# Two-layer transformer trunk with convolution, pooling and top-k sparse attention

A Trainium2 kernel in raw Bass, and a series of changes to it. Each change is traced through the code, then its result is given.

The kernel runs a loop of two layers, each a feed-forward block, a mixing block with convolution, pooling and indexed attention, and a second feed-forward block, over 512 prompt tokens and 32 new tokens. Weights arrive in the three slots of `raw`; the scalar engine rounds them into `w_hi`, `pool` forms the remainder `w_lo`, and PE adds three partial products in PSUM. The vector engine does norms, residual sums and masks, and finds the top-k by rounds of `max` into `top8` and `match_replace`, on `work_p` for the prompt and `work_s` for the new tokens. Semaphores written by hand order everything: `tiles` counts finished PE tiles, `zeroed` counts start-up writes, and `topk` counts top-k steps, 96 plus 64 in each layer.

## The inputs

The reference program's inputs, by name, type and shape:

~~~text
x_prompt: float32 [1, 512, 1024]
x_sample: float32 [8, 4, 1024]
cache_k: float32 [2, 80, 128, 8, 64]
cache_v: float32 [2, 80, 128, 8, 64]
cache_kidx: float32 [2, 80, 128, 64]
state_conv: float32 [2, 8, 2, 256]
state_pool: float32 [2, 8, 15, 256]
page_table: int32 [8, 8]
norm_ffn1: float32 [2, 1024]
ffn1_gate: float32 [2, 1024, 2816]
ffn1_up: float32 [2, 1024, 2816]
ffn1_down: float32 [2, 2816, 1024]
norm_mix: float32 [2, 1024]
w_in: float32 [2, 1024, 3144]
conv_w: float32 [2, 3, 256]
pool_w: float32 [2, 4, 64, 64]
pool_scale: float32 [2, 256]
w_o: float32 [2, 1024, 1024]
norm_ffn2: float32 [2, 1024]
ffn2_gate: float32 [2, 1024, 2816]
ffn2_up: float32 [2, 1024, 2816]
ffn2_down: float32 [2, 2816, 1024]
rel_bias: float32 [32, 8]
norm_final: float32 [1024]
~~~

## The kernel

This version passes the check below. Parts that the changes do not touch are left out, as marked.

~~~python
from contextlib import ExitStack
import numpy as np
import concourse.bass as bass
from concourse import mybir
F32 = mybir.dt.float32
F32R = mybir.dt.float32r
I32 = mybir.dt.int32
ACT = mybir.ActivationFunctionType
ALU = mybir.AluOpType
ds = bass.ds
P = 128
D, SEQ, DEPTH, DB, DT, PAST, PAGE = 1024, 512, 2, 8, 4, 1024, 128
DFF, NH, HD, IH, ID = 2816, 8, 64, 8, 64
WC, WP, WA = 256, 256, 512
NPG = PAST // PAGE
TOK = SEQ + DB * DT
HT = TOK // 2
KC = D // P
FB = DFF // 256
EPS = 1e-6
TOPK_P, TOPK_S = 128, 256
LS = PAST + 8
LT = LS // 3
NEG = -1e30
TAKEN = -3e38
QB = SEQ // P
POOLW = (2, 4, 8, 16)
SCALE = HD ** -0.5
C_BG, C_CG, C_XIN, C_U, C_Q, C_K, C_V, C_QI, C_KI, D_IN = 0, 256, 512, 768, 1024, 1536, 2048, 2560, 3072, 3144
RAW_SLOTS, SPLIT_SLOTS = 3, 6
_CW = dict(ident=128, ones=128, causal=128, causal_new=8, row_of=256, head_of=128, own_query=64, own_batch=64,
# ... lines 32 to 36 left out
NCONST = _n
NTD, NTP = LS + DT - 1, SEQ + P - 1
# ... lines 39 to 63 left out
def bucket_one_hots():
    dist = np.concatenate([PAST + DT - 1 - np.arange(NTD), SEQ - 1 - np.arange(NTP)])
    n = np.maximum(dist, 0)
    nf = np.maximum(n, 1).astype(np.float32)
    large = 16 + (np.log(nf / 16) / np.float32(np.log(8.0)) * 16).astype(np.int32)
    b = np.where(n < 16, n, np.minimum(large, 31))
    return (np.arange(32)[:, None] == b[None, :]).astype(np.float32)
Z_TILES = ['KI', 'WI', 'QI0', 'QI1', 'QI2', 'QI3',
           'CG0', 'XIN0', 'BG0', 'U0', 'Q0', 'Q1', 'Q2', 'Q3', 'K0', 'K1', 'K2', 'K3',
           'V0', 'V1', 'V2', 'V3', 'CG1', 'XIN1', 'BG1', 'U1']
Z_NO = {n: i for i, n in enumerate(Z_TILES)}
MIX = ['STATS', 'ST'] + Z_TILES[:6] + ['WT'] + [f'IS{n}' for n in range(12)]
# ... lines 76 to 83 left out
MIX_NO = {n: i for i, n in enumerate(MIX)}
assert len(MIX_NO) == len(MIX)
T_FFN = 1 + 4 + 12 * (FB - 1) + 8
T_MIX = len(MIX)
T_LAYER = 2 * T_FFN + T_MIX
T_START = 5 + 3
U_FFN, U_MIX = 6 * FB, 36
U_LAYER = 2 * U_FFN + U_MIX
X_LAYER = 8 * FB * 2 + 8
X_START = 5
TOPK_STEPS = 16 * 6 + 32 * 2
POOL_CHAIN = 43
OUT_SMALL = 10
S_IN = 4 + 5 * DEPTH
def trunk(nc, a):
    ctx = ExitStack()
    with ctx:
        sem_n = [0]
        def sem(name):
            sem_n[0] += 1
            return ctx.enter_context(nc.semaphore(name))
        base = 16512
        place = [base]
        def region(nbytes):
            at = place[0]
            place[0] += (nbytes + 31) // 32 * 32
            assert place[0] <= 229368, place[0]
            return at
        def at(name, shape, offset, dt=F32):
            return nc.alloc_sbuf_tensor_at(name, shape, dt, offset=offset)
# ... lines 114 to 118 left out
        kpages = at("kpages", [P, NPG, WA], r_hhi)
        keysT = at("keysT", [P, 4, LS], r_hlo)
        strip = at("strip", [P, NH, SEQ], r_hhi)
        r_cat = region(KC * TOK * 4)
# ... lines 123 to 135 left out
        raw = at("raw", [P, RAW_SLOTS, 1024], r_raw)
        lg = at("lg", [P, 2, LS], r_raw)
        r_whi, r_wlo = region(SPLIT_SLOTS * 4096), region(SPLIT_SLOTS * 4096)
        w_hi = at("w_hi", [P, SPLIT_SLOTS, 1024], r_whi, F32R)
# ... lines 140 to 149 left out
        qT = at("qT", [P, 4, TOK], r_q)
        kidxT = at("kidxT", [ID, 2, LS], r_q)
        cz = at("cz", [P, 4, TOK], r_cz)
        ki = at("ki", [P, TOK], region(TOK * 4))
        wi = at("wi", [P, TOK], region(TOK * 4))
        NUX = 2 + SEQ + DB * 6
        ucx = at("ucx", [P, NUX], region(NUX * 4))
        NPX = 15 + SEQ + DB * 19
# ... lines 158 to 162 left out
        work_p = at("work_p", [P, P * (2 + 3 + 4)], region(P * 9 * 4))
        work_s = at("work_s", [32, LS], region(LS * 4))
        r_vn = region(5 * WA * 4)
        vn = at("vn", [P, 5, WA], r_vn)
        kipages = at("kipages", [P, 2, NPG, ID], r_vn)
        bias_s = at("bias_s", [P, LS], region(LS * 4))
        cst = at("cst", [P, NCONST], region(NCONST * 4))
        rstd = at("rstd", [P, TOK], r_pb)
# ... lines 171 to 176 left out
        qis = at("qis", [ID, DB, 32], region(1024))
        top8 = at("top8", [P, 3, 8], region(96))
        stat = at("stat", [P, 2, 8], region(64))
        sstat = at("sstat", [P, 2, 4], region(32))
# ... lines 181 to 189 left out
        C = lambda name, rows=P, n=None, off=0: cst[0:rows, CO[name] + off:CO[name] + off + (n or _CW[name])]
        ident = C('ident')
        halves = lambda ap: ap.rearrange("p (a b) -> p a b", a=2)
        WOFF = {1: 0, 2: 2 * P, 3: 5 * P}
        ps = ctx.enter_context(nc.psum_tensor("ps", [P, 8, 512], F32))
# ... lines 195 to 205 left out
        s_xrow = [sem("xrow0"), sem("xrow1")]
        zeroed, relx_done, tp_done = sem("zeroed"), sem("relx_done"), sem("tp_done")
        lv_done, st_loaded, pw_loaded, st_done = sem("lv_done"), sem("st_loaded"), sem("pw_loaded"), sem("st_done")
        z_done, wt_done, relu_done, iacc_done = sem("z_done"), sem("wt_done"), sem("relu_done"), sem("iacc_done")
        kidx_loaded = [sem("kidx_loaded0"), sem("kidx_loaded1")]
        kit_done, score_mm, srelu_done, sc_done = sem("kit_done"), sem("score_mm"), sem("srelu_done"), sem("sc_done")
        topk, masks_done = sem("topk_steps"), sem("masks_done")
        pool_chain = sem("pool_chain")
        ucx_done, d_done, qz_done = sem("ucx_done"), sem("d_done"), sem("qz_done")
# ... lines 215 to 229 left out
        def hold(eng, who, s, v):
            eng.wait_ge(s, v)
            eng.sem_inc(passed[who], 1)
        def unit0(l, ph):
            return l * U_LAYER + (0, U_FFN, U_FFN + U_MIX)[ph]
        def tile0(l, ph):
            return l * T_LAYER + T_START + (0, T_FFN, T_FFN + T_MIX)[ph]
        def x0(l, ph):
            return l * X_LAYER + X_START + (0, 8 * FB, 8 * FB + 8)[ph]
        def T(l, name):
            return tile0(l, 1) + MIX_NO[name] + 1
        def norm_no(l, ph):
            return l * 3 + ph
        TAIL = SEQ - 15
        NEWROWS = DB * DT
        rows_of = lambda t: P if t < 4 else NEWROWS
        CONV_TAPS, POOL_SC = 24, 30
# ... lines 247 to 249 left out
            def load(l, ph, i, c, dst, src):
                hold(sp, "sp", units_split, unit0(l, ph) + 6 * i + c + 1)
                sp.dma_start(dst, src).then_inc(loaded[c % 3], 16)
            def k_rows(c):
                return raw[:, c % 3, :].rearrange("p (k n) -> p k n", k=KC)
# ... lines 255 to 258 left out
                def gate_up(i, j, c0):
                    for n, w in enumerate((gate, gate, up, up)):
                        load(l, ph, j, c0 + n, k_rows(c0 + n), w[l, :, :, ds(i * 256 + P * (n % 2), P)])
                def down_rows(i, j, c0):
                    for m in range(2):
                        load(l, ph, j, c0 + m, raw[:, (c0 + m) % 3, :], down[l, ds(i * 256 + m * P, P), :])
# ... lines 265 to 298 left out
            def pages(l, b, pg0, n, dst, src, s):
                for pg in range(pg0, pg0 + n):
                    at_ = b * NPG + pg
                    page = sp.value_load(pt_sb[0:1, at_:at_ + 1], min_val=0, max_val=last_page)
                    sp.dma_start(dst[:, pg, :], src[l, page, :, :]).then_inc(s, 16)
# ... lines 304 to 318 left out
                def z_unit(n):
                    f0 = first_col[Z_TILES[n][:-1]] + P * int(Z_TILES[n][-1])
                    load(l, 1, 0, n + 2, k_rows(n + 2), w_in[l, :, :, f0:f0 + P])
# ... lines 322 to 332 left out
                def keys(b):
                    for hf in range(2):
                        hold(sp, "sp", tiles, T(l, f'KT{b - 1}_{2 * hf + 1}' if b else 'U1'))
                        pages(l, b, 4 * hf, 4, kpages, ck, k_loaded[hf])
# ... lines 337 to 383 left out
        def _(act):
            def raw_loads(l, ph, i, c):
                twice = 16 if c % 3 < 2 else 0
                before = (0, U_FFN, U_FFN + U_MIX)[ph] // 3
                return l * (16 * (U_LAYER // 3) + twice) + 32 * i + 16 * (before + c // 3 + 1) + (twice if ph else 0)
            def hi(l, ph, i, c, n=1024, slot_free=None):
                if slot_free is not None:
                    act.wait_ge(tiles, slot_free)
                act.wait_ge(loaded[c % 3], raw_loads(l, ph, i, c))
                act.activation(w_hi[:, c % 6, 0:n], raw[:, c % 3, 0:n], ACT.Copy).then_inc(units_hi, 1)
            def norm(stats_done, xready, early):
                for c in range(KC):
                    act.wait_ge(x_updates, xready - (KC - 1 - c if early else 0))
                    act.activation(sq[:, c, :], xT[:, c, :], ACT.Square).then_inc(sq_done, 1)
                act.wait_ge(tiles, stats_done)
                act.activation(halves(rstd[:, :]), pair(0), ACT.Sqrt, scale=1.0 / D, bias=epsb[:, 0:1]).then_inc(rt_done, 1)
            def split_h(l, ph):
                for c in range(KC):
                    act.wait_ge(normed_done, norm_no(l, ph) * KC + c + 1)
                    act.activation(h_hi[:, c, :], normed[:, c % 2, :], ACT.Copy,
                                   scale=lv[:, 8 * ph + c:8 * ph + c + 1]).then_inc(hhi_done, 1)
# ... lines 405 to 411 left out
                def silu_of(m, tile):
                    act.wait_ge(tiles, tile)
                    act.activation(halves(silu[:, m, :]), pair(m), ACT.Silu).then_inc(silu_done, 1)
                def act_high(i, down_done):
                    act.wait_ge(tiles, down_done)
                    for m in range(2):
                        act.wait_ge(gu_done, s0 + 2 * i + m + 1)
                        act.activation(act_hi[:, m, :], gated[:, m, :], ACT.Copy).then_inc(acthi_done, 1)
# ... lines 420 to 435 left out
            with act.Fori(0, DEPTH) as l:
# ... lines 437 to 449 left out
                def z(name):
                    act.wait_ge(tiles, T(l, name))
                    act.activation(halves(zdst[name]), pair((Z_NO[name] + 2) % 4), ACT.Copy).then_inc(z_done, 1)
                def hi_m(c):
                    prev = c - 6
                    name = ('KI' if prev < 2 else Z_TILES[max(prev - 2, 1)] if prev < 28 else f'WO{prev - 28}')
                    hi(l, 1, 0, c, slot_free=T(l, name))
                def z_with_hi(first, last, ahead=4):
                    for n in range(first, last):
                        if n + ahead < 6:
                            hi(l, 1, 0, n + ahead)
                        else:
                            hi_m(n + ahead)
                        z(Z_TILES[n])
# ... lines 464 to 466 left out
                for n in range(12):
                    L = (2 + n // 4) * P
# ... lines 469 to 473 left out
                for b in range(DB):
                    act.wait_ge(tiles, T(l, f'KIT{b}'))
                    if b >= 2:
                        hold(act, "act", score_mm, l * DB + b - 1)
                    act.activation(kidxT[:, b % 2, 0:PAST].rearrange("p (a b) -> p a b", a=2), pair(2 + b % 2, ID, 512), ACT.Copy).then_inc(kit_done, 1)
                    act.activation(kidxT[:, b % 2, PAST:PAST + DT], ki[0:ID, SEQ + DT * b:SEQ + DT * (b + 1)], ACT.Copy).then_inc(kit_done, 1)
                    if b == 4:
                        act.wait_ge(score_mm, l * DB + 4)
# ... lines 482 to 484 left out
                act.wait_ge(tiles, T(l, 'SC'))
                act.activation(work_s[:, :].rearrange("p (a b) -> p a b", a=3), ps[0:32, 4:7, 0:LT], ACT.Copy).then_inc(sc_done, 1)
                def tail_and_pooled(j):
                    act.wait_ge(tiles, T(l, f'TL{j}'))
                    act.activation(tail_st[:, j, :], ps[0:47, 0, 0:P], ACT.Copy).then_inc(tail_done, 1)
                    act.activation(conv_st[:, j, 0:P], ps[0:6 * DB, 1, 0:P], ACT.Copy).then_inc(tail_done, 1)
                    act.activation(conv_st[0:2, j, P:2 * P], ps[0:2, 1, P:2 * P], ACT.Copy).then_inc(tail_done, 1)
                    act.wait_ge(tiles, T(l, f'PM{j}'))
                    act.activation(halves(cat[:, 2 + j, :]), pair(1), ACT.Copy, scale=lv[:, POOL_SC + j:POOL_SC + j + 1]).then_inc(pm_done, 1)
# ... lines 494 to 516 left out
                for b in range(DB):
                    for j in range(4):
                        act.wait_ge(tiles, T(l, f'KT{b}_{j}'))
                        if j == 0 and b > 0:
                            hold(act, "act", logit_mm, l * DB + b)
                        act.activation(keysT[:, :, 256 * j:256 * j + 256],
                                       ps[:, 4 + 2 * (j % 2):6 + 2 * (j % 2), :].rearrange("p a (c n) -> p (a c) n", n=256),
                                       ACT.Copy).then_inc(keys_done, 1)
                    act.activation(keysT[:, :, PAST:PAST + DT], kT[:, :, SEQ + DT * b:SEQ + DT * (b + 1)], ACT.Copy).then_inc(keys_done, 1)
                    if b % 4 == 3:
                        act.wait_ge(logit_mm, l * DB + b + 1)
                        act.activation(lg[:, b // 4, :].rearrange("p (a b) -> p a b", a=3), ps[:, 0:3, 0:LT], ACT.Copy, scale=SCALE).then_inc(lg_done, 1)
                    if b == 3:
                        tail_and_pooled(1)
                for g in range(2):
                    act.wait_ge(slog_done, l * 4 + 2 * g + 2)
                    act.activation(lg[:, g, :], lg[:, g, :], ACT.Exp, bias=sstat[:, g, 1:2], accum_out=sstat[:, g, 2:3]).then_inc(sexp_done, 1)
                for n in range(18):
                    if n < 16:
                        L = (n // 4 + 1) * P
                        act.wait_ge(plog_done, l * 64 + 4 * n + 4)
                        for e in range(2):
                            act.activation(probs[:, n % 2, e, 0:L], probs[:, n % 2, e, 0:L], ACT.Exp,
                                           bias=stat[:, n % 2, 2 + e:3 + e], accum_out=stat[:, n % 2, 4 + e:5 + e]).then_inc(pexp_done, 1)
                    if n >= 2:
                        m = n - 2
                        act.wait_ge(tiles, T(l, f'PO{m}'))
                        act.activation(cat[:, 4 + m % 4, P * (m // 4):P * (m // 4) + P], ps[:, 6, 0:P], ACT.Copy).then_inc(po_done, 1)
                    if 1 <= n < 17:
                        L = ((n - 1) // 4 + 1) * P
                        act.wait_ge(tiles, T(l, f'PT{n - 1}'))
                        if n >= 2:
                            act.wait_ge(tiles, T(l, f'PO{n - 2}'))
                        act.activation(pTp[:, :, 0:L], pair(2, P, L), ACT.Copy).then_inc(ppt_done, 1)
                act.wait_ge(sout_done, l * 4 + 4)
                act.wait_ge(po_done, (l + 1) * 16)
                for c in range(KC):
                    act.activation(h_hi[:, c, :], cat[:, c, :], ACT.Copy).then_inc(cathi_done, 1)
                for n in range(8):
                    hi_m(28 + n)
                ffn(l, 1)
            norm(T_START + DEPTH * T_LAYER + 1, X_START + DEPTH * X_LAYER, early=False)
            for c in range(KC):
                act.wait_ge(normed_done, 3 * DEPTH * KC + c + 1)
                act.activation(sq[:, c, :], normed[:, c % 2, :], ACT.Copy, scale=vecs[:, DEPTH * 32 + c:DEPTH * 32 + c + 1]).then_inc(hhi_done, 1)
            for t in range(5):
                act.wait_ge(tiles, T_START + DEPTH * T_LAYER + 2 + t)
                if t >= 2:
                    act.wait_ge(s_y[t % 2], 16 * (t // 2))
                b0 = 2 * (t % 4)
                act.activation(yst[0:rows_of(t), t % 2, :].rearrange("p (a b) -> p a b", a=2), ps[0:rows_of(t), b0:b0 + 2, :], ACT.Copy).then_inc(y_done, 1)
        @block.gpsimd
        def _(pool):
            def lo(l, ph, i, c, n=1024):
                hold(pool, "pool", units_hi, unit0(l, ph) + 6 * i + c + 1)
                pool.tensor_tensor(w_lo[:, c % 6, 0:n], raw[:, c % 3, 0:n], w_hi[:, c % 6, 0:n].bitcast(F32), ALU.subtract).then_inc(units_split, 1)
            def ffn(l, ph):
                for c in range(4):
                    lo(l, ph, 0, c)
                with pool.Fori(0, FB - 1) as j:
                    for c in range(4, 10):
                        lo(l, ph, j, c)
                for c in range(U_FFN - 2, U_FFN):
                    lo(l, ph, 0, c)
            pool.memset(pw[:, :, :], 0.0).then_inc(zeroed, 1)
            pool.wait_ge(tiles, T_START)
            pool.sem_inc(units_split, RAW_SLOTS)
            with pool.Fori(0, DEPTH) as l:
                ffn(l, 0)
                steps = [0]
                def link(ins):
                    steps[0] += 1
                    ins.then_inc(pool_chain, 1)
                    hold(pool, "pool", pool_chain, l * POOL_CHAIN + steps[0])
                new = lambda t, w: t.rearrange("p (b s) -> p b s", s=w)
                ucx_new, ext_new = new(ucx[:, 2 + SEQ:NUX], 6), new(pb[0][:, 15 + SEQ:NPX], 19)
                def conv_products(j):
                    hold(pool, "pool", z_done, l * 26 + (10, 26)[j])
                    hold(pool, "pool", st_done, l + 1)
                    if j == 1:
                        hold(pool, "pool", tiles, T(l, 'TL0'))
                    link(pool.memset(ucx[:, 0:2], 0.0))
                    link(pool.tensor_copy(ucx_new[:, :, 0:2], new(states[:, j, 120:136], 2)))
                    link(pool.tensor_tensor(ucx[:, 2:2 + SEQ], cz[:, 0, 0:SEQ], cz[:, 1, 0:SEQ], ALU.mult))
                    pool.tensor_tensor(ucx_new[:, :, 2:6], new(cz[:, 0, SEQ:TOK], DT), new(cz[:, 1, SEQ:TOK], DT), ALU.mult).then_inc(ucx_done, 1)
                    hold(pool, "pool", ucx_done, l * 2 + j + 1)
                def conv_sum(j):
                    hold(pool, "pool", s_scr, 16)
                    n = NUX - 2
                    t0, t1 = (t[:, 0:n] for t in conv_t)
                    tap = lambda q: lv[:, CONV_TAPS + 2 * q + j:CONV_TAPS + 2 * q + j + 1]
                    link(pool.tensor_scalar(t0, ucx[:, 0:n], tap(0), None, ALU.mult))
                    link(pool.tensor_scalar(t1, ucx[:, 1:n + 1], tap(1), None, ALU.mult))
                    link(pool.tensor_tensor(t0, t0, t1, ALU.add))
                    link(pool.tensor_scalar(t1, ucx[:, 2:n + 2], tap(2), None, ALU.mult))
                    link(pool.tensor_tensor(t0, t0, t1, ALU.add))
                    link(pool.tensor_tensor(cat[:, j, 0:SEQ], t0[:, 0:SEQ], cz[:, 2, 0:SEQ], ALU.mult))
                    link(pool.tensor_tensor(new(cat[:, j, SEQ:TOK], DT), new(conv_t[0][:, SEQ + 2:NUX], 6)[:, :, 0:DT],
                                            new(cz[:, 2, SEQ:TOK], DT), ALU.mult))
                def windows(j):
                    u, (e, s, w) = cz[:, 3, :], pb
                    link(pool.memset(e[:, 0:15], 0.0))
                    link(pool.tensor_copy(ext_new[:, :, 0:15], new(states[:, j, 0:120], 15)))
                    link(pool.tensor_copy(e[:, 15:15 + SEQ], u[:, 0:SEQ]))
                    link(pool.tensor_copy(ext_new[:, :, 15:19], new(u[:, SEQ:TOK], DT)))
                    link(pool.tensor_tensor(s[:, 1:NPX], e[:, 1:NPX], e[:, 0:NPX - 1], ALU.add))
                    if j == 0:
                        link(pool.tensor_tensor(w[64:P, 3:NPX], s[64:P, 3:NPX], s[64:P, 1:NPX - 2], ALU.add))
                    else:
                        link(pool.tensor_tensor(w[:, 3:NPX], s[:, 3:NPX], s[:, 1:NPX - 2], ALU.add))
                        link(pool.tensor_tensor(s[:, 7:NPX], w[:, 7:NPX], w[:, 3:NPX - 4], ALU.add))
                        link(pool.tensor_tensor(w[64:P, 15:NPX], s[64:P, 15:NPX], s[64:P, 7:NPX - 8], ALU.add))
                    link(pool.tensor_copy(w[0:64, 15:NPX], s[0:64, 15:NPX]))
                def pool_diff(j):
                    u, (d, m, w) = cz[:, 3, :], pb
                    link(pool.tensor_scalar(m[:, 15:NPX], w[:, 15:NPX], cst[:, CO['rwin'] + j:CO['rwin'] + j + 1], None, ALU.mult))
                    link(pool.tensor_tensor(m[:, 15:31], w[:, 15:31], cst[:, CO['rcnt'] + 16 * j:CO['rcnt'] + 16 * j + 16], ALU.mult))
                    link(pool.tensor_tensor(d[:, 0:SEQ], m[:, 15:15 + SEQ], u[:, 0:SEQ], ALU.subtract))
                    pool.tensor_tensor(new(d[:, SEQ:TOK], DT), new(m[:, 15 + SEQ:NPX], 19)[:, :, 15:19], new(u[:, SEQ:TOK], DT), ALU.subtract).then_inc(d_done, 1)
                    hold(pool, "pool", d_done, l * 2 + j + 1)
                for c in range(17):
                    lo(l, 1, 0, c, 512 if c < 4 else 1024)
                conv_products(0)
                lo(l, 1, 0, 17)
                conv_sum(0)
                lo(l, 1, 0, 18)
                windows(0)
                lo(l, 1, 0, 19)
                pool_diff(0)
# ... lines 646 to 657 left out
                hold(pool, "pool", tiles, T(l, 'U1'))
                pool.memset(keysT[:, :, PAST + DT:LS], 0.0).then_inc(keys_padded, 1)
                hold(pool, "pool", keys_padded, l + 1)
                conv_products(1)
# ... lines 662 to 670 left out
                assert steps[0] == POOL_CHAIN, steps
                ffn(l, 2)
        @block.vector
        def _(dve):
            def norm(l, k):
                dve.wait_ge(rt_done, k + 1)
                dve.reciprocal(rstd[:, :], rstd[:, :]).then_inc(rstd_done, 1)
                dve.wait_ge(rstd_done, k + 1)
                for c in range(KC):
                    if c >= 2:
                        dve.wait_ge(h_ready if l is not None else hhi_done, k * KC + c - 1)
                    dve.tensor_tensor(normed[:, c % 2, :], xT[:, c, :], rstd[:, :], ALU.mult).then_inc(normed_done, 1)
                    if c >= 1 and l is not None:
                        low(l[0], l[1], k, c - 1)
                if l is not None:
                    low(l[0], l[1], k, KC - 1)
            def low(l, ph, k, c):
                dve.wait_ge(hhi_done, k * KC + c + 1)
                dve.scalar_tensor_tensor(h_lo[:, c, :], normed[:, c % 2, :], lv[:, 8 * ph + c:8 * ph + c + 1],
                                         h_hi[:, c, :].bitcast(F32), ALU.mult, ALU.subtract).then_inc(h_ready, 1)
            def ffn(l, f):
                ph = 2 * f
                t0, s0, xb = tile0(l, ph), (l * 2 + f) * 2 * FB, x0(l, ph)
                norm((l, ph), norm_no(l, ph))
                def gate_up(i, tile, again):
                    for m in range(2):
                        dve.wait_ge(silu_done, s0 + 2 * i + m + 1)
                        if again:
                            dve.wait_ge(act_ready, s0 + 2 * i + m - 1)
                        dve.wait_ge(tiles, tile + m)
                        dve.tensor_tensor(halves(gated[:, m, :]), pair(2 + m), halves(silu[:, m, :]), ALU.mult).then_inc(gu_done, 1)
                def act_low(i):
                    for m in range(2):
                        dve.wait_ge(acthi_done, s0 + 2 * i + m + 1)
                        dve.tensor_tensor(act_lo[:, m, :], gated[:, m, :], act_hi[:, m, :].bitcast(F32), ALU.subtract).then_inc(act_ready, 1)
                def add_down(i, tile):
                    for c in range(KC):
                        dve.wait_ge(x_updates, xb + 8 * i)
                        dve.wait_ge(tiles, tile + c)
                        dve.scalar_tensor_tensor(halves(xT[:, c, :]), pair(c % 4), 0.5, halves(xT[:, c, :]), ALU.mult, ALU.add).then_inc(x_updates, 1)
                gate_up(0, t0 + 4, False)
                act_low(0)
                with dve.Fori(0, FB - 1) as j:
                    gate_up(j + 1, t0 + 12 * j + 8, True)
                    add_down(j, t0 + 12 * j + 10)
                    act_low(j + 1)
                add_down(FB - 1, t0 + T_FFN - 7)
            dve.memset(epsb[:, :], EPS).then_inc(zeroed, 1)
            dve.memset(relx[:, :, :], 0.0).then_inc(relx_done, 1)
            dve.wait_ge(s_in, 16 * S_IN)
            dve.wait_ge(relx_done, 1)
            for t in range(DT):
                for b in range(4):
                    dve.tensor_copy(relx[:, t, :].rearrange("p (b h t) -> p b h t", b=4, h=NH)[:, b, :, t], rel_sb[:, :]).then_inc(relx_done, 1)
            for t in range(5):
                dve.wait_ge(tiles, t + 1)
                r = rows_of(t)
                dve.tensor_copy(xT[:, :, t * P:t * P + r].rearrange("p (a c) n -> p a c n", a=2),
                                ps[:, 2 * (t % 4):2 * (t % 4) + 2, :].rearrange("p a (c n) -> p a c n", n=P)[:, :, :, 0:r]).then_inc(x_updates, 1)
            dve.wait_ge(tiles, 6)
            dve.tensor_copy(vecs[:, :], ps[:, 2, 0:DEPTH * 32 + 8]).then_inc(zeroed, 1)
            dve.wait_ge(tiles, 8)
            dve.tensor_copy(bias_s[:, :].rearrange("p (a b) -> p a b", a=3), ps[:, 0:3, 0:LT]).then_inc(zeroed, 1)
            dve.sem_inc(topk, 3)
            dve.wait_ge(zeroed, 4)
            with dve.Fori(0, DEPTH) as l:
                dve.tensor_copy(lv[:, :], vecs[:, ds(l * 32, 32)]).then_inc(lv_done, 1)
                hold(dve, "dve", lv_done, l + 1)
                ffn(l, 0)
                norm((l, 1), norm_no(l, 1))
                dve.wait_ge(tiles, T(l, 'WT'))
                dve.tensor_scalar(wi_nat[:, :, :], ps[:, 0, 0:4 * P].rearrange("p (t r) -> p t r", t=4)[:, :, P - IH:P], IH ** -0.5, None, ALU.mult).then_inc(wt_done, 1)
                for g in range(2):
                    dve.tensor_tensor(wsel[:, g, :], ps[:, 1, 0:32], C('own_query', n=32, off=32 * g), ALU.mult).then_inc(wt_done, 1)
                q4 = qis[:, :, :].rearrange("p b (c e t) -> p b c e t", e=2, t=DT)
                for e in range(2):
                    for c in range(4):
                        src = (qi[0:ID, c, SEQ:TOK] if e == 0 else ps[0:ID, 1, 32 * (c + 1):32 * (c + 2)])
                        last = dve.tensor_copy(q4[:, :, c, e, :], src.rearrange("p (b t) -> p b t", t=DT))
                        if c == 3:
                            last.then_inc(wt_done, 1)
                dve.memset(kidxT[:, :, PAST + DT:LS], 0.0).then_inc(wt_done, 1)
                dve.wait_ge(wt_done, l * 6 + 6)
                for n in range(12):
                    qb, c = 1 + n // 4, n % 4
                    L = (qb + 1) * P
                    work = work_p[:, WOFF[qb]:WOFF[qb] + L]
                    for e in range(2):
                        w = wi_nat[:, qb, 2 * c + e:2 * c + e + 1]
                        dve.wait_ge(relu_done, l * 12 + n + 1)
                        if c == e == 0:
                            dve.tensor_scalar(work, prelu[:, n % 2, e, 0:L], w, None, ALU.mult).then_inc(iacc_done, 1)
                        else:
                            dve.wait_ge(iacc_done, l * 27 + 2 * n + e)
                            dve.scalar_tensor_tensor(work, prelu[:, n % 2, e, 0:L], w, work, ALU.mult, ALU.add).then_inc(iacc_done, 1)
                dve.wait_ge(iacc_done, l * 27 + 24)
                for qb in range(1, QB):
                    diag = work_p[:, WOFF[qb] + qb * P:WOFF[qb] + (qb + 1) * P]
                    dve.tensor_tensor(diag, diag, C('causal'), ALU.add).then_inc(iacc_done, 1)
                hold(dve, "dve", iacc_done, l * 27 + 27)
                with dve.Fori(0, TOPK_P // 8) as r:
                    for n in range(6):
                        qb = 1 + n % 3
                        work = work_p[:, WOFF[qb]:WOFF[qb] + (qb + 1) * P]
                        hold(dve, "dve", topk, l * TOPK_STEPS + r * 6 + n + 1)
                        if n < 3:
                            dve.max(top8[:, n, :], work).then_inc(topk, 1)
                        else:
                            dve.match_replace(work, top8[:, n - 3, :], work, TAKEN).then_inc(topk, 1)
                hold(dve, "dve", sc_done, l + 1)
                dve.tensor_tensor(work_s[:, PAST:LS], work_s[:, PAST:LS], C('causal_new', 32), ALU.add).then_inc(masks_done, 1)
                hold(dve, "dve", masks_done, l * 3 + 1)
                with dve.Fori(0, TOPK_S // 8) as r:
                    hold(dve, "dve", topk, l * TOPK_STEPS + 96 + r * 2 + 3)
                    dve.max(top8[0:32, 0, :], work_s[:, :]).then_inc(topk, 1)
                    hold(dve, "dve", topk, l * TOPK_STEPS + 96 + r * 2 + 4)
                    dve.match_replace(work_s[:, :], top8[0:32, 0, :], work_s[:, :], TAKEN).then_inc(topk, 1)
                hold(dve, "dve", topk, (l + 1) * TOPK_STEPS + 3)
                for work in (work_s, work_p):
                    dve.tensor_scalar(work[:, :], work[:, :], TAKEN / 2, NEG, ALU.is_gt, ALU.mult).then_inc(masks_done, 1)
                def s_logits(g):
                    b0 = (4, 0)[g]
                    hold(dve, "dve", lgb_done, l * 2 + g + 1)
                    hold(dve, "dve", tiles, T(l, f'MX{g}'))
                    row = lg[:, g, :].rearrange("p (a b) -> p a b", a=3)
                    dve.tensor_tensor_reduce(out=row, in0=ps[:, b0:b0 + 3, 0:LT], in1=row, scale=1.0, scalar=2 * NEG, op0=ALU.add, op1=ALU.max,
                                             accum_out=sstat[:, g, 0:1]).then_inc(slog_done, 1)
                    dve.wait_ge(slog_done, l * 4 + 2 * g + 1)
                    dve.tensor_scalar(sstat[:, g, 1:2], sstat[:, g, 0:1], -1.0, None, ALU.mult).then_inc(slog_done, 1)
                def s_norm(g):
                    n0 = l * 6 + 3 * g
                    dve.wait_ge(sexp_done, l * 2 + g + 1)
                    dve.reciprocal(sstat[:, g, 3:4], sstat[:, g, 2:3]).then_inc(snorm_done, 1)
                    dve.wait_ge(snorm_done, n0 + 1)
                    dve.tensor_scalar(lg[:, g, :], lg[:, g, :], sstat[:, g, 3:4], None, ALU.mult).then_inc(snorm_done, 1)
                    dve.wait_ge(snorm_done, n0 + 2)
                    if g == 1:
                        dve.wait_ge(tiles, T(l, 'PTN0'))
                    new_p = lg[:, g, PAST:PAST + DT].unsqueeze(1).to_broadcast([P, DB, DT])
                    dve.tensor_tensor(pnew[:, :].rearrange("p (b t) -> p b t", t=DT), new_p,
                                      C('own_batch', n=32, off=32 * g).rearrange("p (b t) -> p b t", t=DT), ALU.mult).then_inc(snorm_done, 1)
                def s_transposed(g):
                    if g == 1:
                        dve.wait_ge(sout_mm, l * DB + 4)
                    dve.wait_ge(tiles, T(l, f'PTR{g}'))
                    dve.tensor_copy(pTs[:, :, :].rearrange("p (a k) n -> p a (k n)", a=2), pair((2, 0)[g], P, 512)).then_inc(ptr_done, 1)
                    dve.wait_ge(tiles, T(l, f'PTN{g}'))
                    dve.tensor_copy(pTn[:, :], ps[0:32, (6, 2)[g], 0:P]).then_inc(ptr_done, 1)
                def s_out(g):
                    dve.wait_ge(sout_mm, l * DB + 4 * g + 4)
                    for e in range(2):
                        r = slice(64 * e, 64 * e + 64)
                        src = ps[r, (7, 3)[g], 0:P].rearrange("p (c b q) -> p c b q", c=4, b=4)[:, :, :, DT * e:DT * e + DT]
                        dst = cat[r, 4:8, SEQ + 16 * g:SEQ + 16 * g + 16].rearrange("p c (b t) -> p c b t", t=DT)
                        dve.tensor_copy(dst, src).then_inc(sout_done, 1)
                s_logits(0)
                s_logits(1)
                s_norm(0)
                s_transposed(0)
                s_norm(1)
                s_out(0)
                s_transposed(1)
                s_out(1)
                def p_logits(n):
                    qb, c = n // 4, n % 4
                    L = (qb + 1) * P
                    if n == 0:
                        hold(dve, "dve", strip_loaded, (l + 1) * 16 * NH)
                        hold(dve, "dve", out_nat[0], (l + 1) * 96)
                        hold(dve, "dve", out_nat[1], (l + 1) * 64)
                        hold(dve, "dve", out_small, (l + 1) * 16 * OUT_SMALL + 16)
                    if n >= 2:
                        dve.wait_ge(tiles, T(l, f'PT{n - 2}'))
                    dve.wait_ge(tiles, T(l, f'PL{n}'))
                    dve.scalar_tensor_tensor(probs[:, n % 2, :, 0:L], pair(n % 2, P, L), SCALE,
                                             strip[:, 2 * c:2 * c + 2, SEQ - L:SEQ], ALU.mult, ALU.add).then_inc(plog_done, 1)
                    hold(dve, "dve", plog_done, l * 64 + 4 * n + 1)
                    mask = C('causal') if qb == 0 else work_p[:, WOFF[qb]:WOFF[qb] + L]
                    for e in range(2):
                        row = probs[:, n % 2, e, 0:L]
                        dve.tensor_tensor_reduce(out=row, in0=row, in1=mask, scale=1.0, scalar=2 * NEG, op0=ALU.add, op1=ALU.max,
                                                 accum_out=stat[:, n % 2, e:e + 1]).then_inc(plog_done, 1)
                    dve.wait_ge(plog_done, l * 64 + 4 * n + 3)
                    dve.tensor_scalar(stat[:, n % 2, 2:4], stat[:, n % 2, 0:2], -1.0, None, ALU.mult).then_inc(plog_done, 1)
                def p_norm(n):
                    L = (n // 4 + 1) * P
                    dve.wait_ge(pexp_done, l * 32 + 2 * n + 2)
                    dve.reciprocal(stat[:, n % 2, 6:8], stat[:, n % 2, 4:6]).then_inc(pnorm_done, 1)
                    dve.wait_ge(pnorm_done, l * 48 + 3 * n + 1)
                    for e in range(2):
                        row = probs[:, n % 2, e, 0:L]
                        dve.tensor_scalar(row, row, stat[:, n % 2, 6 + e:7 + e], None, ALU.mult).then_inc(pnorm_done, 1)
# ... lines 863 to 876 left out
        def _(pe):
            ones = C('ones')
            def split_ready(l, ph, i, c):
                pe.wait_ge(units_split, unit0(l, ph) + 6 * i + c + 1 + RAW_SLOTS)
            def product(out, w0, w1, xh, xl, first, last):
                for w, x in ((w0, xh), (w0, xl), (w1, xh)):
                    for hf in range(2):
                        ins = pe.matmul(out[:, hf, :], w, x[:, HT * hf:HT * (hf + 1)],
                                        start=first and w is w0 and x is xh, stop=last and w is w1)
                return ins
            def unit_tile(c, p, ks, wait_h=None, first=True, last=True):
                wh, wl = (w[:, c % 6, 0:P * len(ks)].rearrange("p (k n) -> p k n", k=len(ks)) for w in (w_hi, w_lo))
                for n, k in enumerate(ks):
                    if wait_h is not None:
                        pe.wait_ge(h_ready, wait_h + k + 1)
                    ins = product(pair(p), wh[:, n, :], wl[:, n, :], h_hi[:, k, :], h_lo[:, k, :],
                                  first and n == 0, last and n == len(ks) - 1)
                return ins
            def stats(k, xready):
                pe.wait_ge(x_updates, xready - 3)
                for c in range(KC):
                    pe.wait_ge(sq_done, k * KC + c + 1)
                    for hf in range(2):
                        ins = pe.matmul(pair(0)[:, hf, :], ones, sq[:, c, HT * hf:HT * (hf + 1)], start=c == 0, stop=c == KC - 1)
                ins.then_inc(tiles, 1)
# ... lines 902 to 947 left out
            pe.wait_ge(x_updates, 5)
            pe.wait_ge(zeroed, 3)
            pe.wait_ge(relx_done, 1 + 4 * DT)
            for b in range(3):
# ... lines 952 to 954 left out
            with pe.Fori(0, DEPTH) as l:
# ... lines 956 to 968 left out
                def z(n):
                    split_ready(l, 1, 0, n + 2)
                    unit_tile(n + 2, (n + 2) % 4, range(KC)).then_inc(tiles, 1)
# ... lines 972 to 992 left out
                def index_keys(b):
                    hold(pe, "pe", kidx_loaded[b % 2], l * 4 * 16 * NPG + (b // 2 + 1) * 16 * NPG)
                    hold(pe, "pe", relu_done if b < 2 else kit_done, (l * 12 + 11 + b) if b < 2 else (l * 16 + 2 * b - 3))
                    for pg in range(NPG):
                        ins = pe.transpose(ps[0:ID, 4 + 2 * (b % 2) + pg // 4, P * (pg % 4):P * (pg % 4) + P], kipages[:, b % 2, pg, :], ident)
                    ins.then_inc(tiles, 1)
# ... lines 999 to 1016 left out
                def tail(j):
                    hold(pe, "pe", ucx_done, l * 2 + j + 1)
                    pe.transpose(ps[0:47, 0, 0:P], cz[:, 3, TAIL:TOK], ident)
                    pe.transpose(ps[0:6 * DB, 1, 0:P], ucx[:, 2 + SEQ:NUX], ident)
                    pe.transpose(ps[0:2, 1, P:2 * P], ucx[:, SEQ:SEQ + 2], ident).then_inc(tiles, 1)
                def pool_product(j):
                    hold(pe, "pe", pw_loaded, (l + 1) * 64)
                    hold(pe, "pe", d_done, l * 2 + j + 1)
                    for hf in range(2):
                        ins = pe.matmul(pair(1)[:, hf, :], pw[:, j, :], pb[0][:, HT * hf:HT * (hf + 1)], start=True, stop=True)
                    ins.then_inc(tiles, 1)
# ... lines 1028 to 1076 left out
                def logits(b):
# ... lines 1078 to 1084 left out
                    for t in range(3):
                        for c in range(4):
                            ins = pe.matmul(ps[r:r + 32, t, 0:LT], qz[:, c, b, :], keysT[:, c, LT * t:LT * (t + 1)], start=c == 0, stop=c == 3)
                    ins.then_inc(logit_mm, 1)
                for j in range(4):
# ... lines 1090 to 1105 left out
                for g in range(2):
                    for t in range(3):
                        ins = pe.matmul(ps[:, (4, 0)[g] + t, 0:LT], C('row_of', 32, P, P * g), work_s[:, LT * t:LT * (t + 1)], start=True, stop=True)
                    ins.then_inc(tiles, 1)
                for g in range(2):
# ... lines 1111 to 1173 left out
_INS = ['x_prompt', 'x_sample', 'cache_k', 'cache_v', 'cache_kidx', 'state_conv', 'state_pool', 'page_table',
        'norm_ffn1', 'ffn1_gate', 'ffn1_up', 'ffn1_down', 'norm_mix', 'w_in', 'conv_w', 'pool_w', 'pool_scale', 'w_o',
        'norm_ffn2', 'ffn2_gate', 'ffn2_up', 'ffn2_down', 'rel_bias', 'norm_final']
_OUTS = [('y_prompt', (1, SEQ, D)), ('y_sample', (DB, DT, D)),
# ... lines 1178 to 1181 left out
def kernel(**inputs):
# ... lines 1183 to 1189 left out
    for name, v in given.items():
        arrays[f"in_{name}"] = v
        aps[name] = nc.dram_tensor(f"in_{name}", v.shape, mybir.dt.from_np(v.dtype), kind="ExternalInput").ap()
    for name, shape in _OUTS:
        aps[name] = nc.dram_tensor(f"out_{name}", shape, F32, kind="ExternalOutput").ap()
    aps['scratch'] = nc.dram_tensor("bias_by_distance", (NH, P, NTP), F32, kind="Internal").ap()
# ... lines 1196 to 1199 left out
~~~

## The check

Each version is built for the chip and then run in the instruction-level simulator with its race detector on. The run must end, and the outputs must be finite and agree with the reference within bounds. A version can fail by a data race (a PSUM bank conflict among them), a semaphore race, a deadlock, NaN or inf, wrong values, a read of memory that it has not written, or a refusal by the build. The simulator fills memory that was never written with NaN and refuses most reads of bytes that still belong to an earlier tile.

## Change 1, to the kernel above

~~~diff
--- before.py
+++ after.py
@@ -731,7 +731,7 @@
             dve.tensor_copy(vecs[:, :], ps[:, 2, 0:DEPTH * 32 + 8]).then_inc(zeroed, 1)
             dve.wait_ge(tiles, 8)
             dve.tensor_copy(bias_s[:, :].rearrange("p (a b) -> p a b", a=3), ps[:, 0:3, 0:LT]).then_inc(zeroed, 1)
-            dve.sem_inc(topk, 3)
+            dve.sem_inc(topk, 2)
             dve.wait_ge(zeroed, 4)
             with dve.Fori(0, DEPTH) as l:
                 dve.tensor_copy(lv[:, :], vecs[:, ds(l * 32, 32)]).then_inc(lv_done, 1)
@@ -772,7 +772,7 @@
                     for n in range(6):
                         qb = 1 + n % 3
                         work = work_p[:, WOFF[qb]:WOFF[qb] + (qb + 1) * P]
-                        hold(dve, "dve", topk, l * TOPK_STEPS + r * 6 + n + 1)
+                        hold(dve, "dve", topk, l * TOPK_STEPS + r * 6 + n)
                         if n < 3:
                             dve.max(top8[:, n, :], work).then_inc(topk, 1)
                         else:
@@ -781,11 +781,11 @@
                 dve.tensor_tensor(work_s[:, PAST:LS], work_s[:, PAST:LS], C('causal_new', 32), ALU.add).then_inc(masks_done, 1)
                 hold(dve, "dve", masks_done, l * 3 + 1)
                 with dve.Fori(0, TOPK_S // 8) as r:
+                    hold(dve, "dve", topk, l * TOPK_STEPS + 96 + r * 2 + 2)
+                    dve.max(top8[0:32, 0, :], work_s[:, :]).then_inc(topk, 1)
                     hold(dve, "dve", topk, l * TOPK_STEPS + 96 + r * 2 + 3)
-                    dve.max(top8[0:32, 0, :], work_s[:, :]).then_inc(topk, 1)
-                    hold(dve, "dve", topk, l * TOPK_STEPS + 96 + r * 2 + 4)
                     dve.match_replace(work_s[:, :], top8[0:32, 0, :], work_s[:, :], TAKEN).then_inc(topk, 1)
-                hold(dve, "dve", topk, (l + 1) * TOPK_STEPS + 3)
+                hold(dve, "dve", topk, (l + 1) * TOPK_STEPS + 2)
                 for work in (work_s, work_p):
                     dve.tensor_scalar(work[:, :], work[:, :], TAKEN / 2, NEG, ALU.is_gt, ALU.mult).then_inc(masks_done, 1)
                 def s_logits(g):
~~~

The change primes `topk` with 2 instead of 3 and lowers each wait of `dve` on `topk` in the top-k code by one. Two things are to be checked: whether each `match_replace` on `work_p` waits until the `max` that fills its slot of `top8` has completed, and whether the waits on `topk` around `work_s` require every earlier step to have completed.

Each step k = 6r + n of the `work_p` loop adds one to `topk`, and `dve.sem_inc(topk, 2)` adds 2 with no step behind it. The wait before step k asks for `l * TOPK_STEPS + r * 6 + n`, so beyond the 160 steps of each earlier layer it needs k − 2 completed steps. A `match_replace` reads `top8[:, n - 3, :]`, which step k − 3 writes. The Trainium skill's PSUM page calls the VectorE queue a strict FIFO, so k − 2 completions are steps 0 to k − 3, and the writer is among them. The next round's `max` on that part and slot is also three steps away, and is covered equally.

In trip r of the `work_s` loop, 96 + 2r steps precede the `max`. Its wait for 96 + 2r + 2, less the 2, needs all of them. The wait for 96 + 2r + 3 also needs that `max`. The wait for `(l + 1) * TOPK_STEPS + 2` needs all 160 steps before the masks are formed. Each total equals what has been issued, so every wait can be met.

Verdict: it passes the check.

Result: the version passed the check.

## Change 2, to the kernel above

~~~diff
--- before.py
+++ after.py
@@ -772,7 +772,7 @@
                     for n in range(6):
                         qb = 1 + n % 3
                         work = work_p[:, WOFF[qb]:WOFF[qb] + (qb + 1) * P]
-                        hold(dve, "dve", topk, l * TOPK_STEPS + r * 6 + n + 1)
+                        hold(dve, "dve", topk, l * TOPK_STEPS + r * 6 + n)
                         if n < 3:
                             dve.max(top8[:, n, :], work).then_inc(topk, 1)
                         else:
~~~

The change lowers by one the value of `topk` awaited before each step of the `work_p` top-k loop and leaves the initial `sem_inc` at 3. Two things are to be checked: whether each `max` waits for the previous round's `match_replace` on the same part of `work_p`, and whether each `match_replace` waits for the `max` that writes its slot of `top8`.

`dve.sem_inc(topk, 3)` contributes 3 to `topk`, and each step k = 6r + n of the loop contributes one. The wait before step k now asks for k in layer 0, so only k − 3 completed steps are required, which ends at step k − 4. A `max` in round r ≥ 1 reads the part of `work_p` that step k − 3, the previous round's `match_replace`, rewrites. That step is left out of the wait, so the first place fails from k = 6 on.

The second place fails sooner. At r = 0, n = 3 the `match_replace` reads `top8[:, 0, :]`, written by the `max` at n = 0. Its wait asks for 3, which the priming alone supplies, so not one `max` need have completed. This read of `top8` is a data race with that write.

The Trainium skill's VectorE page says that program order does not make such a read safe, and that one intervening operation removed the stale reads it measured. Two `max` steps intervene here, so it is the check's ordering rule that is broken.

Verdict: it fails with a data race.

Result: the version failed with a data race.

~~~text
RaceCondition: Single-core race (core 0)
READ(top8_107) without proper synchronization with prior op WRITE(top8_107) which is DVE instruction #232, but this READ is only synchronized with DVE instructions through #231.
Prior Instruction I-6607 : DVE Max out=[dt.float32@top8_107_set:[[24, 128], [1, 8]]] in=[dt.float32@work_p_93_set:[[1152, 128], [1, 256]]]  update:S[topk_steps]++1
Current Instruction I-6622 : DVE MatchReplace out=[dt.float32@work_p_93_set:[[1152, 128], [1, 256]]] in=[dt.float32@top8_107_set:[[24, 128], [1, 8]], dt.float32@work_p_93_set:[[1152, 128], [1, 256]]] imm_value=-3e+38  update:S[topk_steps]++1
~~~

## Change 3, on top of change 1

~~~diff
--- before.py
+++ after.py
@@ -772,7 +772,7 @@
                     for n in range(6):
                         qb = 1 + n % 3
                         work = work_p[:, WOFF[qb]:WOFF[qb] + (qb + 1) * P]
-                        hold(dve, "dve", topk, l * TOPK_STEPS + r * 6 + n)
+                        hold(dve, "dve", topk, l * TOPK_STEPS + r * 6 + n + 1)
                         if n < 3:
                             dve.max(top8[:, n, :], work).then_inc(topk, 1)
                         else:
~~~

The change raises by one the value of `topk` awaited before each step of the `work_p` top-k loop, with the initial `sem_inc` at 2. Two things are to be checked: whether every such wait can be met by the priming and the steps issued before it, and whether each `match_replace` starts only after the `max` that fills its slot of `top8` has completed.

Before step k = 6r + n of the `work_p` loop in layer l, `dve` has issued 160l + k top-k steps, and `dve.sem_inc(topk, 2)` has added 2. When those steps finish, `topk` stands at 160l + k + 2. The wait asks for `l * TOPK_STEPS + r * 6 + n + 1`, one below that, so it never depends on a step still to be issued. At l = 0, k = 0 it asks for 1 and finds 2; at l = 1, k = 0 it asks for 161 and finds 162.

Less the priming, the wait needs 160l + k − 1 completions. The Trainium skill's PSUM page states that the VectorE queue is a strict FIFO, so steps 0 to k − 2 of the layer are done. The `max` that fills `top8[:, n - 3, :]` is step k − 3, inside that range, and so is the previous `match_replace` ahead of each `max`. Leaving the loop, the `work_s` wait for 96 + 2 needs all 96 steps, the next one, for 96 + 3, adds the `max`, and `(l + 1) * TOPK_STEPS + 2` needs all 160.

Verdict: it passes the check.

Result: the version passed the check.
